# A change to a kernel

A Trainium2 kernel in raw Bass. Each change is traced through the code before it is run; then its result is given, and at the end why.

## The inputs

From the reference program:

~~~python
D_MODEL = 1024
BATCH = 1
SEQ = 512
DEPTH = 2
GRID_W = 64
CTX_LEN = 256
N_HEADS = 8
QK_NOPE = 64
QK_ROPE = 32
V_HEAD = 64
Q_LORA = 384
KV_LORA = 256
W_ATTN_IN = Q_LORA + KV_LORA + QK_ROPE
ATTN_SCALE = 1.0 / math.sqrt(QK_NOPE + QK_ROPE)
Q_BLOCK = 128
ROPE_THETA = 10000.0
FOURIER_GROUPS = 6
FOURIER_GROUP_W = 64
W_FOURIER = FOURIER_GROUPS * FOURIER_GROUP_W
SSM_GROUP_W = 16
SSM_GROUPS = 24
SSM_STATE = 64
W_SSM = SSM_GROUPS * SSM_GROUP_W
W_IN = W_ATTN_IN + W_FOURIER + W_SSM
N_BRANCH = 3
D_FF = 4 * D_MODEL
EPS = 1e-6
kernel_name = "hybrid_mla_fnet_s5_prefix_block"
~~~

The reference program's inputs, by name, type and shape:

~~~text
x: float32 [1, 512, 1024]
c: float32 [1, 1024]
ctx: float32 [1, 256, 1024]
c_ctx: float32 [1024]
ada_w: float32 [2, 1024, 6144]
ada_b: float32 [2, 6144]
ln1: float32 [2, 1024]
ln2: float32 [2, 1024]
w_in: float32 [2, 1024, 1440]
q_norm: float32 [2, 384]
w_uq: float32 [2, 384, 768]
kv_norm: float32 [2, 256]
w_ukv: float32 [2, 256, 1024]
ssm_a_re: float32 [2, 2, 24, 64]
ssm_a_im: float32 [2, 2, 24, 64]
ssm_log_step: float32 [2, 2, 24]
ssm_b_re: float32 [2, 2, 24, 64, 16]
ssm_b_im: float32 [2, 2, 24, 64, 16]
ssm_c_re: float32 [2, 2, 24, 16, 64]
ssm_c_im: float32 [2, 2, 24, 16, 64]
ssm_d: float32 [2, 384]
w_glu: float32 [2, 384, 384]
b_glu: float32 [2, 384]
w_br_attn: float32 [2, 512, 1024]
w_br_fourier: float32 [2, 384, 1024]
w_br_ssm: float32 [2, 384, 1024]
w_gate: float32 [2, 1024, 3072]
b_gate: float32 [2, 3072]
w_out: float32 [2, 1024, 1024]
w_mlp1: float32 [2, 1024, 4096]
w_mlp2: float32 [2, 4096, 1024]
final_norm: float32 [1024]
~~~

## The kernel

This version passes the check below. Parts that the changes do not touch are left out, as marked.

~~~python
from contextlib import ExitStack
import numpy as np
import concourse.bass as bass
from concourse import mybir
F32 = mybir.dt.float32
F32R = mybir.dt.float32r
ALU = mybir.AluOpType
ACT = mybir.ActivationFunctionType
AXX = mybir.AxisListType.X
P = 128
D = 1024
KD = D // P
LAT, CTX = 512, 256
TOK = LAT + CTX
DEPTH = 2
HEADS = 8
NOPE, ROPE, VH = 64, 32, 64
# ... lines 18 to 20 left out
GROUPS, GP, NS = 24, 16, 64
CH = 8
NC = TOK // CH
NCL, NCC = LAT // CH, CTX // CH
SCAN_NORM = 12
SCAN_SPLIT = 44
SCAN_EARLY = 64
EPS = 1e-6
N_IN, N_GATES, N_BRANCH, N_OUT, QUARTERS = 12, 24, 10, 8, 4
GATES, BRANCHES = N_IN, N_IN + N_GATES
# ... lines 31 to 37 stand in the diff
    gates = [("gate", k) for k in range(1, N_GATES)]
    return (gates[:before - 1] + [("y", i) for i in range(3)] + gates[before - 1:before - 1 + between]
            + [("glu", o) for o in range(3)] + gates[before - 1 + between:-1]
            + [("key", 0), ("query", 0), ("query", 1), gates[-1]])
RAW_SLOTS, W_SLOTS = 2, 4
ADA_TILES = 48
ADA_BLOCKS = ADA_TILES // 8
ADA_FIRST, ADA_MIXER = 2, ADA_BLOCKS
S5_PARTS = 6
SG = GROUPS // S5_PARTS
MLP_ADA, MLP_IN, MLP_OUT = 3, 24, 40
# ... lines 49 to 52 left out
class Signal:
    def __init__(self, sem, book):
        self.sem, self.book, self.new = sem, book, {}
        self.n, self.body, self.first = 0, None, 0
    def mark(self, key, by=1):
        self.n += by
        self.new[key] = (self.n, self.body)
        return by
    def at(self, key, turn=0):
        n, body = self.book.get(key, (1, None))
        if body is not None:
            n = turn * self.book["loop", body] + n
        return n
    def start_loop(self, name):
        self.body, self.first = name, self.n
    def end_loop(self, turns):
        k = self.n - self.first
# ... lines 70 to 72 left out
def build(nc, A, out, book):
    ctx = ExitStack()
    with ctx:
        BASE = 1152
        EXTRA, CONST = BASE, BASE + 15744
        RING = CONST + 8640
        HREG = RING + (RAW_SLOTS + 2 * W_SLOTS) * KD * P * 4
        REST = HREG + 2 * KD * TOK * 4
        def at(name, off, shape, dt=F32):
            return nc.alloc_sbuf_tensor_at(name, shape, dt, offset=off)
# ... lines 83 to 115 left out
        hh = at("hh", HREG, [P, KD, TOK], F32R)
        hl = at("hl", HREG + KD * TOK * 4, [P, KD, TOK], F32R)
        def rest(name, off, shape, dt=F32):
            return at(name, REST + off, shape, dt)
# ... lines 120 to 126 left out
        gt = at("gt", EXTRA, [P, 3, TOK])
        gl = (at("gl0", EXTRA, [P, 3, TOK]), at("gl1", HREG + 36864, [P, 3, TOK]))
# ... lines 129 to 135 left out
        toep = rest("toep", 67584, [P, GROUPS, P])
        wglu = rest("wglu", 79872, [P, 3, 3 * P])
        pq = rest("pq", 49152, [P, TOK // P, 3, 2 * P])
        dft_l = rest("dft_l", 89088, [P, LAT // P, 2, LAT])
        dft_c = rest("dft_c", 105472, [P, CTX // P, 2, CTX])
        c64 = rest("c64", 109568, [P, 2 * P])
# ... lines 142 to 148 stand in the diff
        oal = rest("oal", 89088 + 12288, [P, 4, TOK], F32R)
        mh = rest("mh", 0, [P, KD, TOK], F32R)
        ml = rest("ml", 24576, [P, KD, TOK], F32R)
        acc = rest("acc", 73728, [P, TOK])
        tmp = rest("tmp", 76800, [P, TOK])
        mf = rest("mf", 79872, [P, 2, TOK])
        osh = at("osh", HREG, [P, 3, TOK], F32R)
        osl = at("osl", HREG + 9216, [P, 3, TOK], F32R)
        ofh = at("ofh", HREG + 18432, [P, 3, TOK], F32R)
        ofl = at("ofl", HREG + 27648, [P, 3, TOK], F32R)
# ... lines 159 to 171 left out
        xo = rest("xo", 73728, [P, KD, LAT])
# ... lines 173 to 182 left out
        L0.bbz = at("bbz0", EXTRA + 9216, [P, 2, 2, GROUPS, GP])
        L0.bin = [rest(f"bin0{j}", 39936 + 4096 * j, [P, 2, SG, CH, GP]) for j in range(2)]
        L0.t_in = [rest("t_in00", 79872, [P, SG * CH * GP]), at("t_in01", EXTRA + 4096, [P, SG * CH * GP])]
        L0.cz = [rest(f"cz0{j}", 55296 + 5120 * j, [P, 2, SG, CH + 2, GP]) for j in range(2)]
        L0.t_out = [at(f"t_out0{j}", EXTRA + 4096 + 2560 * j, [P, SG * (CH + 2) * GP]) for j in range(2)]
# ... lines 188 to 197 left out
        L1.bbz = rest("bbz1", W + 18432, [P, 2, 2, GROUPS, GP])
        L1.vsb = rest("vsb1", W + 24576, [P, 2, 15 * GP])
        L1.p_out = at("p_out1", EXTRA + 8192, [P, CH + 2, 2, GROUPS])
        L1.p_in = at("p_in1", EXTRA + 10112, [P, CH, 2, GROUPS])
        binT = at("binT", EXTRA + 11648, [P, SG, 2, P])
        first_at = ([HREG + 4096 * j for j in (0, 1, 2, 6, 7, 8)] + [EXTRA, REST + 82944]
# ... lines 204 to 210 stand in the diff
        rows_mlp = rest("rows_mlp", W + 26496, [P, 256])
        ps = ctx.enter_context(nc.psum_tensor("ps", [P, 4, 1024], F32))
        def dram(name, shape):
            return nc.dram_tensor(name, shape, F32, kind="Internal").ap()
        bin_d = dram("bin_d", (P, GROUPS * 2 * P))
        cout_d = dram("cout_d", (DEPTH, P, GROUPS * 2 * P))
# ... lines 217 to 219 left out
        g_d = (dram("g_d0", (N_GATES, P, TOK)), dram("g_d1", (N_GATES, P, LAT)))
        x_d = dram("x_d", (P, KD, TOK))
        signals = []
        def signal(name):
            signals.append(Signal(ctx.enter_context(nc.semaphore(name)), book.setdefault(name, {})))
# ... lines 225 to 229 left out
        ada_used = signal("ada_used")
        ada_row = signal("ada_row")
        ada_turned = signal("ada_turned")
# ... lines 233 to 236 left out
        w_used = signal("w_used")
# ... lines 238 to 301 left out
        v_act = signal("v_act")
# ... lines 303 to 305 left out
        exp_ready = signal("exp_ready")
        rsum_ready = signal("rsum_ready")
        p_ready = signal("p_ready")
        pt_done = signal("pt_done")
        pt_evac = signal("pt_evac")
        pv_done = signal("pv_done")
        oh_ready = signal("oh_ready")
        ol_ready = signal("ol_ready")
        os_hi = signal("os_hi")
        os_lo = signal("os_lo")
        g_ready = signal("g_ready")
        g_stored = [signal(f"g_stored{u}") for u in range(3)]
        gl_in = [signal(f"gl_in{u}") for u in range(2)]
        br_done = signal("br_done")
        br_dve = signal("br_dve")
# ... lines 321 to 334 left out
        def product(pe, p, w, kts, xh, xl, n, first, last):
            ins = None
            for i, (kw, kx) in enumerate(kts):
                for j, (ww, xx) in enumerate(((whi, xh), (whi, xl), (wlo, xh))):
                    for a, b in spans(n):
                        ins = pe.matmul(ps[:, p % 4, a:b], ww[:, w % W_SLOTS, kw * P:(kw + 1) * P],
                                        xx[:, kx, a:b], start=(first and i == 0 and j == 0),
                                        stop=(last and i == len(kts) - 1 and j == 2))
            return ins
        def product_step(pe, p, w, k, xh, xl, n):
# ... lines 345 to 350 stand in the diff
            pe.wait_ge(sq_used.sem, sq_used.at((key, KD - 1)))
            for b in range(n // P):
                ins = pe.matmul(ps[:, 3, 2 * b:2 * b + 2], sqa[:, b * P:b * P + P], ones[:, 0:2], start=True, stop=True)
            ins.then_inc(sq_summed.sem, sq_summed.mark(key))
            pe_spread(pe, key, n)
        def pe_spread(pe, key, n):
# ... lines 357 to 361 left out
        def ada_home(i):
            if i < ADA_FIRST:
                o = ps[:, 2, 512 * i:512 * i + 512]
                return o[:, 0:256], rows_first[:, i], o[:, 256:272]
            if i < ADA_MIXER:
                return ps[:, 3, 768:1024], rows_mixer[:, :], ps[:, 3, 768:784]
            c = 256 + 16 * (i - ADA_MIXER)
            return ps[:, 3, 0:256], rows_mlp[:, :], ps[:, 3, c:c + 16]
        def ada_slot(s):
            if s < 8 * ADA_FIRST:
# ... lines 372 to 378 stand in the diff
            i, u = divmod(s, 8)
            sums = ada_home(i)[0]
            w, slot = ada_slot(s)
            pe.wait_ge(ada_full[slot].sem, ada_full[slot].at(s | 1 if s < 8 * ADA_FIRST else s))
            for j in range(4):
                ins = pe.matmul(sums[32 * j:32 * j + 32], svec[:, u, :], w[:, 256 * j:256 * j + 256],
                                start=(u == 0), stop=(u == 7))
            ins.then_inc(ada_used.sem, ada_used.mark(s))
        def pe_turn(pe, i):
# ... lines 388 to 392 left out
            ins.then_inc(ada_turned.sem, ada_turned.mark(i))
        def act_rows(act, i):
            sums, rows, _ = ada_home(i)
            act.wait_ge(ada_used.sem, ada_used.at(8 * i + 7))
            if i > ADA_FIRST:
                act.wait_ge(ada_turned.sem, ada_turned.at(i - 1))
            act.copy(rows, sums).then_inc(ada_row.sem, ada_row.mark(i))
        def dve_ada(dve, i):
            l, b = divmod(i, ADA_BLOCKS)
            o = ada_home(i)[2].rearrange("p (q j c) -> p q j c", q=2, c=2)
            dve.wait_ge(ada_turned.sem, ada_turned.at(i))
# ... lines 404 to 407 left out
        def dve_gain(dve, l, w, k0, k1):
            r0 = ada_tile((1, 4)[w], k0)
            dve.scalar_tensor_tensor(gain[:, l, w, k0:k1], ada[:, l, r0:r0 + k1 - k0, :], 1.0,
                                     ln[:, l, w, k0:k1].unsqueeze(2).to_broadcast([P, k1 - k0, 2]),
                                     ALU.add, ALU.mult).then_inc(ada_ready.sem, ada_ready.mark(("gain", l, w, k0)))
            dve.wait_ge(ada_ready.sem, ada_ready.at(("gain", l, w, k0)))
# ... lines 414 to 419 left out
        def pe_half(pe, l, h):
# ... lines 421 to 424 left out
            elif h >= 2:
# ... lines 426 to 431 left out
        def pe_kernels(pe, l, c):
# ... lines 433 to 435 left out
            elif c >= 2:
# ... lines 437 to 445 left out
        def act_half(act, l, h):
# ... lines 447 to 454 left out
            act.copy(o.rearrange("p g r s -> p (g r s)"), half_bank(l, h)).then_inc(
# ... lines 456 to 460 left out
        def act_kernels(act, l, c):
# ... lines 462 to 465 left out
            act.copy(s5[l].vsb[:, u, :], kernel_bank(l, c)).then_inc(prep_act.sem, prep_act.mark((l, "v", c)))
        def store_outputs(sp, l, c):
            u = c % 2
            sp.wait_ge(prep_dve.sem, prep_dve.at((l, "out", c)))
            sp.dma_start(cout_d[l].rearrange("p (r g s) -> p r g s", r=2, g=GROUPS)[:, :, SG * c:SG * c + SG, :],
                         s5[l].cz[u][:, :, :, 1:CH + 1, :].rearrange("p r g a b -> p r g (a b)")).then_inc(
                             c_stored[u].sem, c_stored[u].mark((l, c), 16))
        def store_kernels(sp, l, c):
            u = c % 2
            sp.wait_ge(prep_act.sem, prep_act.at((l, "v", c)))
            for j in range(SG):
                v = s5[l].vsb[32 * j:32 * j + GP, u, 0:P]
                window = bass.AP(v.tensor, v.offset, [v.ap[0], (GP, CH), (1, P)])
                sp.dma_start(toep_d[l].rearrange("(r p) g f -> p r g f", p=GP)[:, :, SG * c + j, :], window).then_inc(
# ... lines 480 to 490 left out
        def pe_layer(pe, l):
            n, ncl = (TOK, NC) if l == 0 else (LAT, NCL)
            t0 = l * N_TILES
            full = [(k, k) for k in range(KD)]
            def tile(i, p):
                wait_w(pe, t0 + i)
                product(pe, p, t0 + i, full, hh, hl, TOK if i < 6 else n, True, True).then_inc(
                    w_used.sem, w_used.mark(t0 + i))
            def first_tiles(tiles, k):
                pe.wait_ge(lo_ready.sem, lo_ready.at((l, 1, k)))
                for i in tiles:
                    ins = product_step(pe, i, t0 + i, k, hh, hl, TOK)
                    if k == KD - 1:
                        ins.then_inc(w_used.sem, w_used.mark(t0 + i))
# ... lines 505 to 515 left out
            if l == 0:
                wait_w(pe, t0)
                wait_w(pe, t0 + 1)
                for k in range(KD // 2):
                    first_tiles(range(2), k)
                    pe_ada(pe, 8 + 2 * k)
                    pe_ada(pe, 9 + 2 * k)
# ... lines 523 to 528 left out
            else:
                for i in range(3):
                    wait_w(pe, t0 + i)
# ... lines 532 to 607 left out
            for tab, a, e, b0, nb in ((dft_l, 0, LAT, 0, 4),) + ((dft_c, LAT, TOK, 4, 2),) * (n > LAT):
# ... lines 609 to 654 left out
            for s, (what, k) in enumerate(order):
# ... lines 656 to 659 left out
                elif order[s - 4][0] == "gate":
                    pe.wait_ge(g_ready.sem, g_ready.at((l, order[s - 4][1])))
                elif order[s - 4][0] == "y":
                    pe.wait_ge(y_evac.sem, y_evac.at((l, order[s - 4][1])))
                elif order[s - 4][0] == "glu":
# ... lines 665 to 667 left out
                elif what == "y":
# ... lines 669 to 674 left out
                elif what == "glu":
# ... lines 676 to 680 left out
                            ins = pe.matmul(ps[:, p, a:b], wglu[:, i, k * P:k * P + P], yg[:, i, a:b],
                                            start=(i == 0), stop=(i == 2))
                    ins.then_inc(glu_done.sem, glu_done.mark((l, k)))
                elif what == "key":
                    pe.wait_ge(pw_in[0].sem, pw_in[0].at((l, 0)))
                    pe.wait_ge(sn_scale.sem, sn_scale.at((l, 0)))
# ... lines 687 to 693 stand in the diff
                    project_q(h2, 1)
                pe.wait_ge(ropes.sem, ropes.at(("q", l, h2, 0, 2)))
                pe.wait_ge(q_act.sem, q_act.at((l, h2, 0)))
# ... lines 697 to 703 stand in the diff
                        pe.wait_ge(ropes.sem, ropes.at(("q", l, h2, 1, 2)))
                        pe.wait_ge(q_act.sem, q_act.at((l, h2, 1)))
                    if u >= 2:
                        pe.wait_ge(exp_ready.sem, exp_ready.at((l, h2, u - 2)))
                    keys = spans(TOK) if b < 4 else [(512, 768)]
                    for a, e in keys:
# ... lines 710 to 726 stand in the diff
                    pe.wait_ge(ol_ready.sem, ol_ready.at((l, h2 - 1)))
                project_v(h2)
                scores(1)
# ... lines 730 to 737 stand in the diff
                    pe.wait_ge(p_ready.sem, p_ready.at((l, h2, u)))
                    if u >= 1:
                        pe.wait_ge(pt_evac.sem, pt_evac.at((l, h2, u - 1)))
                    kb = range(6) if b < 4 else range(4, 6)
                    if h2 == 0 and u == 0:
                        pe.wait_ge(g_ready.sem, g_ready.at((l, N_GATES - 1)))
# ... lines 744 to 781 stand in the diff
            pe.wait_ge(br_dve.sem, br_dve.at((l, KD - 1, 1)))
            for k in range(KD):
                pe.wait_ge(msplit_l.sem, msplit_l.at((l, k)))
                for m in range(3):
                    ins = product_step(pe, m, w + m, k, mh, ml, n)
                    if k == KD - 1:
                        ins.then_inc(w_used.sem, w_used.mark(w + m))
            for m in range(3, N_OUT):
                wait_w(pe, w + m)
                pe.wait_ge(x_add.sem, x_add.at((l, m - 3)))
                product(pe, m % 3, w + m, full, mh, ml, n, True, True).then_inc(w_used.sem, w_used.mark(w + m))
            pe_norm(pe, (l, 2), n)
            pe.wait_ge(x_add.sem, x_add.at((l, KD - 1)))
            base = t0 + MLP
            for t in range(QUARTERS * 16):
                q, m = divmod(t, 16)
                pairs = mlp_pairs(l)
                if t >= pairs:
                    pq_, pm = divmod(t - pairs, 16)
# ... lines 801 to 805 left out
                if t == 2:
                    for k in range(KD):
                        pe.wait_ge(lo_ready.sem, lo_ready.at((l, 2, k)))
                        for i in range(3):
                            ins = product_step(pe, i, base + i, k, hh, hl, n)
                            if k == KD - 1:
                                ins.then_inc(w_used.sem, w_used.mark(base + i))
                elif t > 2 and m < KD:
                    product(pe, t % pairs, base + t, full, hh, hl, n, True, True).then_inc(
                        w_used.sem, w_used.mark(base + t))
                elif m == KD:
# ... lines 817 to 819 left out
                    ins.then_inc(w_used.sem, w_used.mark(base + t))
                elif m > KD:
                    product(pe, t % pairs, base + t, full, midh, midl, n, True, True).then_inc(
                        w_used.sem, w_used.mark(base + t))
                if l == 0:
                    step = t - MLP_ADA
                    if 0 < step <= ADA_TILES and step % 8 == 0:
                        pe_turn(pe, ADA_MIXER + step // 8 - 1)
                    if 0 <= step < ADA_TILES:
                        pe_ada(pe, ADA_TILES + step)
# ... lines 830 to 839 left out
        block = ctx.enter_context(nc.Block())
        @block.tensor
        def _(pe):
            pe.wait_ge(ident_in.sem, ident_in.at(0))
            pe.wait_ge(silu_ready.sem, silu_ready.at(0))
            for k in range(KD):
# ... lines 846 to 850 left out
                pe_ada(pe, k)
# ... lines 852 to 860 left out
        @block.sync
        def _(sp):
            def load_ada(step):
                w, slot = ada_slot(step)
                sp.dma_start(w[:], A["ada_w"][step]).then_inc(ada_full[slot].sem, ada_full[slot].mark(step, 16))
            def load_w(t):
                if t >= RAW_SLOTS:
                    sp.wait_ge(w_split.sem, 2 * (t - RAW_SLOTS + 1))
                sp.dma_start(raw[:, t % RAW_SLOTS, :], w_main[t]).then_inc(raw_full[t % RAW_SLOTS].sem, 16)
            for step in range(KD):
                load_ada(step)
            load_w(0)
            load_w(1)
            for step in range(KD, 2 * KD):
                load_ada(step)
            for t in range(2, n_all):
                load_w(t)
                for what, c in FIRST_STORES.get(t, ()):
                    (store_outputs if what == "out" else store_kernels)(sp, 0, c)
                late = t - (MLP + MLP_OUT + 6)
                if 0 <= late < 2 * S5_PARTS and late % 2 == 0:
                    store_outputs(sp, 1, late // 2)
                    store_kernels(sp, 1, late // 2)
                if t == BRANCHES + W_SLOTS + RAW_SLOTS - 1:
                    for u in range(3):
# ... lines 886 to 893 stand in the diff
                    if step == 0:
                        sp.wait_ge(br_dve.sem, br_dve.at((0, KD - 2, 2)))
                    if step >= 2:
                        sp.wait_ge(ada_used.sem, ada_used.at(ADA_TILES + step - 2))
                    load_ada(ADA_TILES + step)
        @block.gpsimd
        def _(pool):
            def split(t0, u, i):
                pool.wait_ge(raw_full[u % 2].sem, i * 32 + 16 * (u // 2 + 1))
                if t0:
                    pool.wait_ge(w_used.sem, i * 4 + (u - 3))
# ... lines 905 to 915 left out
        def act_squares(act, key, n):
            l, w = key
            for k in range(KD):
                if w == 2:
                    act.wait_ge(x_add.sem, x_add.at((l, k)))
                elif l:
                    act.wait_ge(x_add.sem, x_add.at((l - 1, "mlp", QUARTERS - 1, k)))
                elif k % 2 == 0:
# ... lines 924 to 941 left out
        def act_hi(act, l, w, n, k):
            at_ = ada_tile(0 if w == 1 else 3, k)
            act.wait_ge(nt_ready.sem, nt_ready.at((l, w, k)))
            for s, (a, b) in enumerate(spans(n)):
                ins = act.activation(hh[:, k, a:b], nt[:, k % 2, a:b], ACT.Identity, bias=ada[:, l, at_, s:s + 1])
            ins.then_inc(hi_ready.sem, hi_ready.mark((l, w, k)))
        def act_layer(act, l):
            n, ncl = (TOK, NC) if l == 0 else (LAT, NCL)
# ... lines 950 to 966 left out
            def evacuate(i, dst, p):
                act.wait_ge(w_used.sem, w_used.at(l * N_TILES + i))
                m = TOK if i < 6 else n
                act.copy(dst[:, 0:m], pair(p, m)).then_inc(in_act.sem, in_act.mark((l, i)))
# ... lines 971 to 999 left out
            act.wait_ge(w_used.sem, w_used.at(l * N_TILES + 5))
            act.copy(kk[64:128, 1, :], ps[64:128, 2, 0:TOK]).then_inc(in_act.sem, in_act.mark((l, 5)))
            if l == 0:
                act_kernels(act, 0, 1)
            for q in range(6):
                act.wait_ge(bu_done.sem, bu_done.at((l, q)))
                for ri in range(2):
                    v = ps[0:64, 3 - q % 2, ri * 512:ri * 512 + 4 * NC].rearrange("p (g c) -> p g c", c=NC)
                    o = ss[0:64, :, ri, 4 * q:4 * q + 4].rearrange("p j g -> p g j")
                    act.copy(o[:, :, 1 + NCC:1 + NC], v[:, :, 0:NCL])
                    ins = act.copy(o[:, :, 1:1 + NCC], v[:, :, NCL:NC])
# ... lines 1011 to 1029 left out
            act.activation(rs_q[:, 0:n], ps[:, 2, 0:n], ACT.Sqrt, bias=eps_col[:, 0:1], scale=1.0 / (KQ * P)).then_inc(
                sn_root.sem, sn_root.mark((l, 0)))
            evacuate(10, zf[:, 1], 0)
            evacuate(11, zf[:, 2], 1)
            def gate(k, p):
                m, j = divmod(k, 3)
# ... lines 1036 to 1042 stand in the diff
                act.dma_start(g_d[l][k], gt[:, k % 3, 0:n]).then_inc(
                    g_stored[k % 3].sem, g_stored[k % 3].mark((l, k), 16))
            for j in range(2):
                act.wait_ge(c_stored[j].sem, c_stored[j].at((l, S5_PARTS - 2 + j)))
                act.wait_ge(v_stored[j].sem, v_stored[j].at((l, S5_PARTS - 2 + j)))
            gate(0, 3)
            act.wait_ge(sn_scale.sem, sn_scale.at((l, 1)))
            for b in range(n // P):
                act.wait_ge(fr_a.sem, fr_a.at((l, b)))
                act.copy(pq[:, b, :, :].rearrange("p i c -> p (i c)"), ps[:, (2, 0)[b % 2], 0:768]).then_inc(
# ... lines 1053 to 1060 left out
            if n > LAT:
                act.wait_ge(fr_tab.sem, fr_tab.at((l, 3)))
                load_outputs(1)
            for i in range(3):
                act.wait_ge(fr_b.sem, fr_b.at((l, i)))
                act.copy(of[:, i, 0:n], ps[:, (3, 1, 2)[i], 0:n]).then_inc(fr_evac.sem, fr_evac.mark((l, i)))
            for j in range(2 if n > LAT else 1, 3):
# ... lines 1068 to 1070 left out
            def states_early():
                act.wait_ge(scan.sem, scan.at((l, SCAN_EARLY - 1)))
                if l == 0:
                    act.copy(o[0:64, NCL:NC], v[0:64, 0:NCC])
                ins = act.copy(o[0:64, 0:SCAN_EARLY - NCC], v[0:64, NCC:SCAN_EARLY])
                if l:
                    ins = act.copy(o[64:128, NC - SCAN_EARLY:NCL], v[64:128, SCAN_EARLY - 1:NC - 1 - NCL:-1])
# ... lines 1078 to 1082 left out
            def states_late():
                act.wait_ge(scan.sem, scan.at((l, NC - 1)))
                act.copy(o[0:64, SCAN_EARLY - NCC:NCL], v[0:64, SCAN_EARLY:NC]).then_inc(
# ... lines 1086 to 1104 left out
            def copy_keys(h2, p=2):
                act.wait_ge(k_done.sem, k_done.at((l, h2)))
                act.copy(kk[0:64, 0, :], ps[0:64, p, 0:TOK])
                act.copy(kk[0:64, 1, :], ps[64:128, p, 0:TOK]).then_inc(k_act.sem, k_act.mark((l, h2)))
            def copy_query(h2, j, p):
                act.wait_ge(q_done.sem, q_done.at((l, h2, j)))
                act.copy(qq[0:64, j, 0:n], ps[0:64, p, 0:n]).then_inc(q_act.sem, q_act.mark((l, h2, j)))
            order = slots(l)
            y0, glu0 = order.index(("y", 0)), order.index(("glu", 0))
            for s, (what, k) in enumerate(order):
# ... lines 1115 to 1121 left out
                elif what == "gate":
# ... lines 1123 to 1131 left out
                elif what == "glu":
                    act.wait_ge(glu_done.sem, glu_done.at((l, k)))
                    if k == 0:
                        act.wait_ge(gelu.sem, gelu.at((l, 2)))
                    act.activation(yp[:, k, 0:n], ps[:, p, 0:n], ACT.Sigmoid, bias=b_glu[:, l, k:k + 1]).then_inc(
                        glu_sig.sem, glu_sig.mark((l, k)))
                elif what == "key":
                    act.wait_ge(os_ready.sem, os_ready.at((l, 2)))
# ... lines 1140 to 1152 stand in the diff
                        act.wait_ge(v_done.sem, v_done.at((l, h2 - 1)))
                    act.dma_start(pws[(h2 + 1) % 2][:, :], A["w_pair"][l, h2 + 1]).then_inc(
                        pw_in[(h2 + 1) % 2].sem, pw_in[(h2 + 1) % 2].mark((l, h2 + 1), 16))
                if h2:
# ... lines 1157 to 1163 stand in the diff
                        act.wait_ge(pt_done.sem, pt_done.at((l, h2, u - 3)))
                    a = 0 if units[u][1] < 4 else 512
                    act.activation(pr[:, u % 3, a:TOK], ps[:, u % 2, a:TOK], ACT.Exp,
                                                      bias=nmx[:, u % 4:u % 4 + 1], scale=SCALE,
                                                      accum_out=sm[:, u % 4:u % 4 + 1]).then_inc(
                                                          exp_ready.sem, exp_ready.mark((l, h2, u)))
                exponent(0)
                act.wait_ge(v_done.sem, v_done.at((l, h2)))
                act.copy(vv[:].rearrange("p b v -> p (b v)"), ps[:, 3, 0:TOK]).then_inc(v_act.sem, v_act.mark((l, h2)))
                for u, (j, b) in enumerate(units):
                    if u + 1 < len(units):
                        exponent(u + 1)
                    if h2 == 1 and u < 6:
# ... lines 1177 to 1198 stand in the diff
            for m in range(KD):
                act.wait_ge(m_ready.sem, m_ready.at((l, m)))
                act.mul(mh[:, m, 0:n], mf[:, m % 2, 0:n], 0.5).then_inc(msplit_h.sem, msplit_h.mark((l, m)))
                if m + 2 < KD:
                    act.dma_start(gl[m % 2][:, :, 0:n], g_d[l][3 * m + 6:3 * m + 9].rearrange("j p t -> p j t")).then_inc(
                        gl_in[m % 2].sem, gl_in[m % 2].mark((l, m + 2), 16))
# ... lines 1205 to 1207 left out
            for t in range(QUARTERS * 16):
                q, m = divmod(t, 16)
                if m < KD:
                    act.wait_ge(w_used.sem, w_used.at(base + t))
# ... lines 1212 to 1218 left out
                if l == 0:
# ... lines 1220 to 1225 left out
                    step = t - MLP_ADA
                    if 0 <= step < ADA_TILES and step % 8 == 7:
                        act_rows(act, ADA_MIXER + step // 8)
# ... lines 1229 to 1239 left out
        @block.scalar
        def _(act):
# ... lines 1242 to 1262 left out
            act_squares(act, (DEPTH, 1), LAT)
            act_root(act, (DEPTH, 1), LAT)
# ... lines 1265 to 1284 left out
        def dve_norm(dve, l, w, n, first=0, last=KD):
            def lo(k):
                dve.wait_ge(hi_ready.sem, hi_ready.at((l, w, k)))
                at_ = ada_tile(0 if w == 1 else 3, k)
                for s, (a, b) in enumerate(spans(n)):
# ... lines 1290 to 1292 left out
            for k in range(first, last):
                if k >= 2:
                    dve.wait_ge(lo_ready.sem, lo_ready.at((l, w, k - 2)))
                for s, (a, b) in enumerate(spans(n)):
# ... lines 1297 to 1299 left out
                if k > first:
# ... lines 1301 to 1313 left out
        def dve_layer(dve, l):
            n, ncl = (TOK, NC) if l == 0 else (LAT, NCL)
            order = slots(l)
            def inputs(i):
                dve.wait_ge(w_used.sem, w_used.at(l * N_TILES + i))
# ... lines 1319 to 1358 left out
            def steps(first, last):
                for c in range(first, last):
# ... lines 1361 to 1412 left out
            nq = n // P
            dve.wait_ge(os_ready.sem, os_ready.at((l, 2)))
            for h2 in range(4):
                for j in range(2):
                    dve.wait_ge(q_done.sem, q_done.at((l, h2, j)))
                    if j or h2:
# ... lines 1419 to 1425 stand in the diff
                    c = u % 4
                    dve.tensor_reduce(mx[:, c:c + 1], ps[:, u % 2, (0 if b < 4 else 512):TOK],
                                                         AXX, ALU.max).then_inc(
                                                             max_ready.sem, max_ready.mark((l, h2, u)))
                    dve.wait_ge(max_ready.sem, max_ready.at((l, h2, u)))
# ... lines 1431 to 1434 left out
                for u, (j, b) in enumerate(units):
                    dve.wait_ge(exp_ready.sem, exp_ready.at((l, h2, u)))
# ... lines 1437 to 1443 left out
                    if u + 2 < len(units):
                        maximum(u + 2)
                    if h2 == 2 and u < 6:
                        hi, lo, src = ((osh, osl, osm), (ofh, ofl, of))[u // 3]
                        dve.wait_ge(os_hi.sem, os_hi.at((l, u)))
                        dve.tensor_tensor(lo[:, u % 3, 0:n], src[:, u % 3, 0:n], hi[:, u % 3, 0:n].bitcast(F32),
                                          ALU.subtract).then_inc(os_lo.sem, os_lo.mark((l, u)))
                dve.wait_ge(oh_ready.sem, oh_ready.at((l, h2)))
                if l == 0:
                    dve_ada(dve, ADA_FIRST + h2)
                    if h2 == 2:
                        dve_gain(dve, 0, 1, 0, KD)
                dve.tensor_tensor(oal[:, h2, 0:n], ps[:, 3, 0:n], oah[:, h2, 0:n].bitcast(F32),
                                                    ALU.subtract).then_inc(ol_ready.sem, ol_ready.mark((l, h2)))
# ... lines 1458 to 1461 left out
            def branch_ready(m, j):
                b = 10 * m + ENDS[j]
                if b % 8 == 7:
                    dve.wait_ge(w_used.sem, w_used.at(l * N_TILES + BRANCHES + b // 8))
                else:
                    dve.wait_ge(br_done.sem, br_done.at((l, m, j)))
            for m in range(KD):
                dve.wait_ge(gl_in[m % 2].sem, gl_in[m % 2].at((l, m)))
                for j in range(3):
# ... lines 1471 to 1475 left out
                    dve.scalar_tensor_tensor((acc, tmp, tmp)[j][:, 0:n], gl[m % 2][:, j, 0:n], 1.0,
                                             pair(3 * m + j, n), ALU.add, ALU.mult).then_inc(
                                                 br_dve.sem, br_dve.mark((l, m, j)))
                    if j == 1:
                        dve.wait_ge(br_dve.sem, br_dve.at((l, m, 1)))
# ... lines 1481 to 1484 left out
                    if j == 2:
                        dve.wait_ge(br_dve.sem, br_dve.at((l, m, 2)))
# ... lines 1487 to 1489 left out
            def residual(m, p, row):
                for s, (a, b) in enumerate(spans(n)):
# ... lines 1492 to 1496 left out
            for m in range(KD):
                dve.wait_ge(w_used.sem, w_used.at(l * N_TILES + OUTS + m))
# ... lines 1499 to 1506 left out
            for t in range(QUARTERS * 16):
                q, m = divmod(t, 16)
# ... lines 1509 to 1518 left out
                else:
                    m -= KD
                    dve.wait_ge(w_used.sem, w_used.at(base + t))
# ... lines 1522 to 1524 left out
                if l == 0:
# ... lines 1526 to 1534 left out
                    if t == MLP_ADA + ADA_TILES + 2:
                        for i in range(ADA_MIXER, 2 * ADA_BLOCKS):
# ... lines 1537 to 1546 left out
        def tt(dve, o, a, b, op, key=None):
            steps_done[0] += 1
            do(dve, dve.tensor_tensor(o, a, b, op), key or ("step", steps_done[0]))
        def ts(dve, o, a, c1, c2, op1, op2=None):
            steps_done[0] += 1
            do(dve, dve.tensor_scalar(o, a, c1, c2, op1, op2) if op2 else dve.tensor_scalar(o, a, c1, c2, op1),
               ("step", steps_done[0]))
        def stt(dve, o, a, c, b, op1, op2, key=None):
            steps_done[0] += 1
            do(dve, dve.scalar_tensor_tensor(o, a, c, b, op1, op2), key or ("step", steps_done[0]))
# ... lines 1557 to 1585 left out
        def powers(dve, l):
# ... lines 1587 to 1596 left out
            for by in (1, 2, 4):
                src, dst, f = pw8[:, 1:1 + by], pw8[:, 1 + by:1 + 2 * by], pw8[:, by]
                br, bi = (f[:, c].unsqueeze(1).to_broadcast([P, by, GROUPS]) for c in range(2))
                ta, tb = (v[:, 0:by * GROUPS].rearrange("p (a b) -> p a b", b=GROUPS) for v in (t1, t2))
                cmul(dve, dst[:, :, 0], dst[:, :, 1], src[:, :, 0], src[:, :, 1], br, bi, ta, tb)
# ... lines 1602 to 1660 left out
        @block.vector
        def _(dve):
# ... lines 1663 to 1677 left out
            invert(dve, (DEPTH, 1), LAT)
            for k in range(KD):
                dve.scalar_tensor_tensor(xo[:, k, :], x[:, k, 0:LAT], fnorm[:, k:k + 1],
                                                            ps[:, 3, 0:LAT], ALU.mult, ALU.mult).then_inc(
# ... lines 1682 to 1684 left out
def lay_out(inp):
# ... lines 1686 to 1688 left out
    rows = np.concatenate([a["x"][0], a["ctx"][0]], 0)
    t = {"x_t": f(rows.T.reshape(KD, P, TOK).transpose(1, 0, 2))}
    t["cvec"] = f(np.stack([a["c"][0], a["c_ctx"]], -1).reshape(KD, P, 2).transpose(1, 0, 2))
# ... lines 1692 to 1700 left out
    t["ln"] = f(np.stack([cols(a["ln1"]), cols(a["ln2"])], 2))
    t["fnorm"] = f(cols(a["final_norm"]))
    t["qkn"] = f(np.concatenate([cols(a["q_norm"]), cols(a["kv_norm"])], -1))
# ... lines 1704 to 1707 left out
    main, pairs = [], []
    for l in range(L):
        w = a["w_in"][l]
        r0 = QL + KVL
        kr = w[:, r0:r0 + ROPE]
        kr = np.concatenate([kr, kr[:, swap]], 1)
        f0, s0 = r0 + ROPE, r0 + ROPE + 384
# ... lines 1715 to 1723 stand in the diff
        for q in range(QUARTERS):
            main.append(w1[q * KD:(q + 1) * KD])
            main.append(w2[:, :, q * D:(q + 1) * D])
        q = a["w_uq"][l].reshape(QL, HEADS, NOPE + ROPE)
        q = np.concatenate([q, q[:, :, NOPE:][:, :, swap]], 2)
        kv = a["w_ukv"][l].reshape(KVL, HEADS, NOPE + VH)
        for h in range(0, HEADS, 2):
# ... lines 1731 to 1733 left out
            pairs.append(np.concatenate([*qt, kt, vt], 1))
    t["w_main"] = f(np.concatenate(main))
    t["w_pair"] = f(np.stack(pairs).reshape(L, HEADS // 2, P, 1280))
    t["w_glu"] = f(np.stack([a["w_glu"][l].reshape(3, P, 384).transpose(1, 0, 2).reshape(P, -1) for l in range(L)]))
    la = []
    for l in range(L):
        re, im = (a[n][l].transpose(0, 2, 1).reshape(P, GROUPS) for n in ("ssm_a_re", "ssm_a_im"))
        st = np.broadcast_to(a["ssm_log_step"][l][:, None, :], (2, NS, GROUPS)).reshape(P, GROUPS)
        la.append(np.stack([re, im, st], 1))
    t["ssm_a"] = f(np.stack(la))
    t["ssm_b"] = f(np.stack([a[n].transpose(0, 1, 3, 2, 4).reshape(L, P, GROUPS, GP)
                             for n in ("ssm_b_re", "ssm_b_im")], 2))
    t["ssm_c"] = f(np.stack([a[n].transpose(0, 1, 4, 2, 3).reshape(L, P, GROUPS, GP)
# ... lines 1747 to 1750 left out
    pos = np.arange(LAT)
    ang = np.concatenate([(pos // 64).astype(np.float32)[:, None] * inv, (pos % 64).astype(np.float32)[:, None] * inv], 1)
    tab = np.zeros((P, TOK), np.float32)
    tab[64:96] = 1.0
    tab[64:80, :LAT] = tab[80:96, :LAT] = np.cos(ang).T
    tab[96:112, :LAT], tab[112:128, :LAT] = -np.sin(ang).T, np.sin(ang).T
# ... lines 1757 to 1760 left out
    for name, n in (("dft_l", LAT), ("dft_c", CTX)):
        c, s = dft(n)
        m = np.stack([c, -s], 1) / np.sqrt(n)
# ... lines 1764 to 1766 left out
    t["c64"] = f((np.concatenate([np.kron(eye, c), np.kron(eye, s)], 1) / 8.0).astype(np.float32))
    return t
def kernel(**inputs):
# ... lines 1770 to 1773 left out
    for _ in range(2):
        nc = bacc.Bacc("TRN2", target_bir_lowering=False, num_devices=1, dynamic_dma_scratch_size=1024)
        aps = {k: nc.dram_tensor(f"in_{k}", v.shape, F32, kind="ExternalInput").ap() for k, v in arrays.items()}
        out = nc.dram_tensor("out_t", (P, KD, LAT), F32, kind="ExternalOutput").ap()
# ... lines 1778 to 1780 left out
    return np.ascontiguousarray(y.transpose(2, 1, 0).reshape(1, LAT, D))
~~~

## The check

Each version is built for the chip and then run in the instruction-level simulator with its race detector on. The run must end, and the outputs must be finite and agree with the reference within bounds. A version can fail by a data race, a semaphore race, a deadlock, NaN or inf, wrong values, a read of memory that it has not written, or a refusal by the build. The simulator fills memory that was never written with NaN and refuses most reads of bytes that still belong to an earlier tile.

## Change 1, to the kernel above

~~~diff
--- before.py
+++ after.py
@@ -31,7 +31,7 @@
 OUTS = BRANCHES + N_BRANCH
 MLP = OUTS + N_OUT
 N_TILES = MLP + QUARTERS * 16
-ENDS = (3, 6, 9)
+ENDS = (2, 5, 9)
 TURN = (0, 3, 1, 2)
 def slots(l):
     before, between = ((6, 3), (14, 4))[l]
@@ -142,7 +142,7 @@
         qq = rest("qq", 49152, [P, 2, TOK])
         vv = rest("vv", 55296, [P, TOK // P, P])
         pr = rest("pr", 58368, [P, 3, TOK])
-        pt = rest("pt", 67584, [P, TOK // P, LAT])
+        pts = (rest("pt0", 67584, [P, 2, TOK // P, 2 * P]), at("pt1", HREG + 36864, [P, 2, TOK // P, 2 * P]))
         pws = (rest("pw0", 30720, [P, 1280]), rest("pw1", 79872, [P, 1280]))
         rt = rest("rt", 84992, [P, TOK])
         oah = rest("oah", 89088, [P, 4, TOK], F32R)
@@ -204,7 +204,7 @@
                     + [HREG + 4096 * j for j in (3, 4, 5, 9, 10, 11)] + [REST + 105472, REST + 109568])
         ada_first = [at(f"ada_first{j}", o, [P, D]) for j, o in enumerate(first_at)]
         ada_mixer = [at(f"ada_mixer{j}", o, [P, D]) for j, o in enumerate(
-            [EXTRA + 4096 * j for j in range(3)] + [HREG + 36864 + 4096 * j for j in range(3)])]
+            [EXTRA + 4096 * j for j in range(3)] + [REST + 35840])]
         ada_mlp = [at(f"ada_mlp{j}", EXTRA + 4096 * j, [P, D]) for j in range(2)]
         rows_first = rest("rows_first", 7168, [P, 2, 256])
         rows_mixer = at("rows_mixer", EXTRA + 12288, [P, 256])
@@ -345,6 +345,8 @@
             return product(pe, p, w, [(k, k)], xh, xl, n, k == 0, k == KD - 1)
         def mlp_pairs(l):
             return 3 if l == 0 else 4
+        def pt_slot(l, h2, g):
+            return ((TOK if l == 0 else LAT) // 256 * h2 + g + 1) % 2
         def wait_w(pe, t):
             pe.wait_ge(w_split.sem, 2 * (t + 1))
         def pe_norm(pe, key, n):
@@ -372,7 +374,7 @@
                 return ada_first[s], s // 2
             s -= 8 * ADA_FIRST
             if s < 8 * (ADA_MIXER - ADA_FIRST):
-                return ada_mixer[s % 6], s % 6
+                return ada_mixer[s % 4], s % 4
             s -= 8 * (ADA_MIXER - ADA_FIRST)
             return ada_mlp[s % 2], s % 2
         def pe_ada(pe, s):
@@ -687,7 +689,32 @@
                     project_k(0, p)
                 elif what == "query":
                     project_q(0, k, range(KQ), p)
+            def branch(seq):
+                m, j = divmod(seq, 3)
+                p = seq % 4
+                xs = ([(osh, osl, k) for k in range(3)], [(ofh, ofl, k) for k in range(3)],
+                      [(oah, oal, k) for k in range(4)])[j]
+                if seq >= 4:
+                    pe.wait_ge(br_dve.sem, br_dve.at((l, (seq - 4) // 3, (seq - 4) % 3)))
+                elif seq == 0:
+                    pe.wait_ge(exp_ready.sem, exp_ready.at((l, 3, 2 * nq - 1)))
+                    pe.wait_ge(os_lo.sem, os_lo.at((l, 5)))
+                elif seq == 2:
+                    pe.wait_ge(ol_ready.sem, ol_ready.at((l, 3)))
+                first = ENDS[j] + 1 - len(xs)
+                for i, (xh, xl, k) in enumerate(xs):
+                    b = 10 * m + first + i
+                    t = t0 + BRANCHES + b // 8
+                    if b % 8 == 0:
+                        wait_w(pe, t)
+                    ins = product(pe, p, t, [(b % 8, k)], xh, xl, n, i == 0, i == len(xs) - 1)
+                    if b % 8 == 7:
+                        ins.then_inc(w_used.sem, w_used.mark(t))
+                    elif i == len(xs) - 1:
+                        ins.then_inc(br_done.sem, br_done.mark((l, m, j)))
             nq = n // P
+            groups = nq // 2
+            units = [(j, b) for b in range(nq) for j in range(2)]
             for h2 in range(4):
                 if h2:
                     project_k(h2)
@@ -697,7 +724,6 @@
                 pe.wait_ge(k_act.sem, k_act.at((l, h2)))
                 if h2 == 0:
                     pe.wait_ge(ropes.sem, ropes.at(("k", l, 3)))
-                units = [(j, b) for j in range(2) for b in range(nq)]
                 def scores(u):
                     j, b = units[u]
                     if u == 1:
@@ -710,17 +736,21 @@
                         ins = pe.matmul(ps[:, u % 2, a:e], qq[0:96, j, b * P:b * P + P], kk[0:96, j, a:e],
                                         start=True, stop=True)
                     ins.then_inc(sc_done.sem, sc_done.mark((l, h2, u)))
-                def mix(u):
-                    j, b = units[u]
-                    if u == 3:
-                        pe.wait_ge(v_act.sem, v_act.at((l, h2)))
-                    pe.wait_ge(pt_evac.sem, pt_evac.at((l, h2, u)))
-                    o = ps[j * VH:(j + 1) * VH, 3, 0:512] if b == 3 else ps[j * VH:(j + 1) * VH, 3, 512:768]
-                    kb = range(6) if b < 4 else range(4, 6)
+                def mix(g, third):
+                    kb = range(6) if g < 2 else range(4, 6)
+                    if third == 0:
+                        if g == 0:
+                            pe.wait_ge(v_act.sem, v_act.at((l, h2)))
+                        pe.wait_ge(pt_evac.sem, pt_evac.at((l, h2, 4 * g + 3)))
                     for c in kb:
-                        ins = pe.matmul(o, vv[:, c, j * VH:(j + 1) * VH], pt[:, c, 0:(512 if b == 3 else 256)],
-                                        start=(c == kb[0]), stop=(c == 5))
-                    ins.then_inc(pv_done.sem, pv_done.mark((l, h2, j, b)))
+                        if c // 2 != third:
+                            continue
+                        for j in range(2):
+                            ins = pe.matmul(ps[j * VH:(j + 1) * VH, 3, 256 * g:256 * g + 256],
+                                            vv[:, c, j * VH:(j + 1) * VH], pts[pt_slot(l, h2, g)][:, j, c, :],
+                                            start=(c == kb[0]), stop=(c == 5))
+                    if third == 2:
+                        ins.then_inc(pv_done.sem, pv_done.mark((l, h2, g)))
                 modulation = ADA_FIRST + h2 if l == 0 else None
                 scores(0)
                 if h2:
@@ -730,8 +760,8 @@
                 for u, (j, b) in enumerate(units):
                     if u + 2 < len(units):
                         scores(u + 2)
-                    if u and units[u - 1][1] in (3, 5):
-                        mix(u - 1)
+                    if u >= 5 and (u - 5) % 4 < 3:
+                        mix((u - 5) // 4, (u - 5) % 4)
                     if h2 < 3 and u >= len(units) - 2:
                         pe.wait_ge(exp_ready.sem, exp_ready.at((l, h2, len(units) - 2)))
                         project_q(h2 + 1, 0, range(u - len(units) + 2, u - len(units) + 3))
@@ -744,38 +774,21 @@
                     for c in kb:
                         ins = pe.transpose(ps[:, 2, c * P:c * P + P], pr[:, u % 3, c * P:c * P + P], ident[:, :])
                     ins.then_inc(pt_done.sem, pt_done.mark((l, h2, u)))
-                    if l == 0 and 6 <= u < 10:
-                        for s in range(2 * u - 12, 2 * u - 10):
-                            pe_ada(pe, 8 * modulation + s)
+                    if l == 0 and 2 <= u < 10:
+                        if u == 2:
+                            pe.wait_ge(v_act.sem, v_act.at((l, h2)))
+                        pe_ada(pe, 8 * modulation + u - 2)
                 if h2 < 3:
                     project_q(h2 + 1, 0, range(2, KQ))
+                else:
+                    branch(0)
                 if l == 0:
                     pe_turn(pe, modulation)
-                mix(len(units) - 1)
-            def branch(m, j, p, xs):
-                first = ENDS[j] + 1 - len(xs)
-                for i, (xh, xl, k) in enumerate(xs):
-                    b = 10 * m + first + i
-                    t = t0 + BRANCHES + b // 8
-                    if b % 8 == 0:
-                        wait_w(pe, t)
-                    ins = product(pe, p, t, [(b % 8, k)], xh, xl, n, i == 0, i == len(xs) - 1)
-                    if b % 8 == 7:
-                        ins.then_inc(w_used.sem, w_used.mark(t))
-                    elif i == len(xs) - 1:
-                        ins.then_inc(br_done.sem, br_done.mark((l, m, j)))
-            for m in range(KD):
-                for j in range(3):
-                    seq = 3 * m + j
-                    if seq >= 4:
-                        pe.wait_ge(br_dve.sem, br_dve.at((l, (seq - 4) // 3, (seq - 4) % 3)))
-                    elif seq == 0:
-                        pe.wait_ge(exp_ready.sem, exp_ready.at((l, 3, 2 * nq - 1)))
-                        pe.wait_ge(pt_evac.sem, pt_evac.at((l, 3, 2 * nq - 1)))
-                        pe.wait_ge(ol_ready.sem, ol_ready.at((l, 3)))
-                        pe.wait_ge(os_lo.sem, os_lo.at((l, 5)))
-                    branch(m, j, seq % 4, ([(oah, oal, k) for k in range(4)], [(osh, osl, k) for k in range(3)],
-                                           [(ofh, ofl, k) for k in range(3)])[j])
+                for third in range(3):
+                    if third == 2 or groups == 2:
+                        mix(groups - 1, third)
+            for seq in range(1, 3 * KD):
+                branch(seq)
             w = t0 + OUTS
             for m in range(3):
                 wait_w(pe, w + m)
@@ -886,8 +899,8 @@
                         sp.wait_ge(g_stored[u].sem, g_stored[u].at((0, N_GATES - 3 + u)))
                     sp.wait_ge(w_used.sem, w_used.at(BRANCHES - 1))
                     for step in range(8 * ADA_FIRST, 8 * ADA_MIXER):
-                        if step >= 8 * ADA_FIRST + 6:
-                            sp.wait_ge(ada_used.sem, ada_used.at(step - 6))
+                        if step >= 8 * ADA_FIRST + 4:
+                            sp.wait_ge(ada_used.sem, ada_used.at(step - 4))
                         load_ada(step)
                 step = t - (MLP + MLP_ADA + 2)
                 if t < N_TILES and 0 <= step < ADA_TILES:
@@ -1036,7 +1049,7 @@
                 act.wait_ge(w_used.sem, w_used.at(l * N_TILES + GATES + k))
                 if k >= 3:
                     act.wait_ge(g_stored[k % 3].sem, g_stored[k % 3].at((l, k - 3)))
-                b = (0, 2, 1)[j]
+                b = (2, 1, 0)[j]
                 act.activation(gt[:, k % 3, 0:n], pair(p, n), ACT.Tanh, bias=b_gate[:, l, b * KD + m:b * KD + m + 1],
                                scale=0.5).then_inc(g_ready.sem, g_ready.mark((l, k)))
                 act.wait_ge(g_ready.sem, g_ready.at((l, k)))
@@ -1140,13 +1153,14 @@
                     copy_keys(0, p)
                 elif what == "query":
                     copy_query(0, k, p)
-            def load_gates():
-                for i in range(3):
-                    act.wait_ge(g_stored[i].sem, g_stored[i].at((l, N_GATES - 3 + i)))
-                for m in range(2):
-                    act.dma_start(gl[m][:, :, 0:n], g_d[l][3 * m:3 * m + 3].rearrange("j p t -> p j t")).then_inc(
-                        gl_in[m].sem, gl_in[m].mark((l, m), 16))
+            def load_gates(m):
+                act.dma_start(gl[m][:, :, 0:n], g_d[l][3 * m:3 * m + 3].rearrange("j p t -> p j t")).then_inc(
+                    gl_in[m].sem, gl_in[m].mark((l, m), 16))
             nq = n // P
+            groups = nq // 2
+            units = [(j, b) for b in range(nq) for j in range(2)]
+            for i in range(3):
+                act.wait_ge(g_stored[i].sem, g_stored[i].at((l, N_GATES - 3 + i)))
             for h2 in range(4):
                 if h2 < 3:
                     if h2:
@@ -1157,7 +1171,6 @@
                     copy_query(h2, 0, 0)
                     copy_keys(h2)
                     copy_query(h2, 1, 1)
-                units = [(j, b) for j in range(2) for b in range(nq)]
                 def exponent(u):
                     act.wait_ge(nmax_ready.sem, nmax_ready.at((l, h2, u)))
                     if u >= 3:
@@ -1177,22 +1190,26 @@
                         hi, src = ((osh, osm), (ofh, of))[u // 3]
                         act.copy(hi[:, u % 3, 0:n], src[:, u % 3, 0:n]).then_inc(os_hi.sem, os_hi.mark((l, u)))
                     act.wait_ge(pt_done.sem, pt_done.at((l, h2, u)))
-                    q0 = (b % 4) * P
-                    if b in (0, 4) and u:
-                        head, block = (j - 1, nq - 1) if b == 0 else (j, 3)
-                        act.wait_ge(pv_done.sem, pv_done.at((l, h2, head, block)))
+                    q0 = (b % 2) * P
+                    g = b // 2
+                    if u % 4 == 0 and groups * h2 + g >= 2:
+                        before, done = divmod(groups * h2 + g - 2, groups)
+                        act.wait_ge(pv_done.sem, pv_done.at((l, before, done)))
                     k0 = 0 if b < 4 else 4
-                    act.copy(pt[:, k0:6, q0:q0 + P],
+                    act.copy(pts[pt_slot(l, h2, g)][:, j, k0:6, q0:q0 + P],
                                               ps[:, 2, k0 * P:TOK].rearrange("p (k q) -> p k q", q=P)).then_inc(
                                                   pt_evac.sem, pt_evac.mark((l, h2, u)))
-                    if l == 0 and u == 9:
+                    if l == 0 and u == 10:
                         act_rows(act, ADA_FIRST + h2)
                     if h2 == 3 and l and u == 1:
-                        load_gates()
-                if h2 == 3 and l == 0:
-                    act.wait_ge(ada_turned.sem, ada_turned.at(ADA_MIXER - 1))
-                    load_gates()
-                act.wait_ge(pv_done.sem, pv_done.at((l, h2, 1, 3 if nq == 4 else 5)))
+                        load_gates(0)
+                if h2 == 3:
+                    act.wait_ge(pv_done.sem, pv_done.at((l, 3, groups - 2)))
+                    load_gates(1)
+                    if l == 0:
+                        act.wait_ge(ada_turned.sem, ada_turned.at(ADA_MIXER - 1))
+                        load_gates(0)
+                act.wait_ge(pv_done.sem, pv_done.at((l, h2, groups - 1)))
                 act.copy(oah[:, h2, 0:n], ps[:, 3, 0:n]).then_inc(oh_ready.sem, oh_ready.mark((l, h2)))
             act.wait_ge(oh_ready.sem, oh_ready.at((l, 3)))
             act.dma_start(x[:, :, :], A["x_t"] if l == 0 else x_d).then_inc(x_in.sem, x_in.mark(("out", l), 16))
@@ -1419,7 +1436,7 @@
                         dve.wait_ge(ropes.sem, ropes.at(("q", l, h2 - (1 - j), 1 - j, 2)))
                     p = j if h2 else TURN[order.index(("query", j)) % 4]
                     rotate(dve, ps[:, p, :], (qq[:, j],), rt, n, ("q", l, h2, j))
-                units = [(j, b) for j in range(2) for b in range(nq)]
+                units = [(j, b) for b in range(nq) for j in range(2)]
                 def maximum(u):
                     j, b = units[u]
                     dve.wait_ge(sc_done.sem, sc_done.at((l, h2, u)))
@@ -1715,9 +1732,9 @@
         w = np.concatenate([w[:, s0:], w[:, QL:r0], kr, kr, w[:, :QL], w[:, f0:s0]], 1)
         main.append(tiles(w))
         g = tiles(a["w_gate"][l])
-        main.append(np.stack([g[b * KD + m] for m in range(KD) for b in (0, 2, 1)]))
+        main.append(np.stack([g[b * KD + m] for m in range(KD) for b in (2, 1, 0)]))
         ba, bf, bs = (tiles(a[n][l]) for n in ("w_br_attn", "w_br_fourier", "w_br_ssm"))
-        br = np.concatenate([np.concatenate([ba[m], bs[m], bf[m]], 1) for m in range(KD)], 1)
+        br = np.concatenate([np.concatenate([bs[m], bf[m], ba[m]], 1) for m in range(KD)], 1)
         main.append(br.reshape(P, N_BRANCH, D).transpose(1, 0, 2))
         main.append(tiles(a["w_out"][l]))
         w1, w2 = tiles(a["w_mlp1"][l]), tiles(a["w_mlp2"][l])
~~~

### Trace

1. The hunks, in order.
- `ENDS` becomes (2, 5, 9): block ends for the three branches.
- `pt` becomes two buffers: `pt0` at REST+67584 and `pt1` at HREG+36864, each `[P, 2, 6, 256]`.
- `ada_mixer` falls from six slots to four, the fourth at REST+35840; `ada_slot` uses `s % 4`.
- `pt_slot(l, h2, g)` is added.
- PE: `branch(seq)` moves up; `units` becomes b-major; `mix(g, third)` replaces `mix(u)`; `pe_ada` runs one step a unit for u = 2..9; `branch(0)` goes into the tail of head 3.
- SP: the ada distance falls from 6 to 4.
- ACT: gate order (2, 1, 0), `load_gates(m)`, a new `pv_done` wait, `act_rows` at u = 10.
- DVE: `units`. Host: gate and branch weights are reordered.

2. Space. `pt0` is 2\*6\*256\*4 = 12288 bytes, so it ends at 79872, where `pw1` begins. `pt1` ends at HREG+49152, which is REST (2\*8\*768\*4 = 49152). The `o*` buffers end at HREG+27648+9216 = 36864, so `pt1` overlaps only the end of `hl` and `gl1`. The fourth ada slot covers REST+35840..39936, starting where `pw0` ends (30720+5120). Other owners of that range stand in lines left out; no printed tensor overlaps it during the mixer.

3. Is `hl` still read when `pt1` is first written? ACT evaluates every gate behind `w_used.at(l * N_TILES + GATES + k)`, the last being the last slot, before head 0. These are the last products on `hl` before the MLP norm. Closed.

4. Slots. For l = 0, groups = 3 and `pt_slot` = (3\*h2 + g + 1) % 2, alternating over a running index G. ACT waits, at u % 4 == 0 and G >= 2, on `pv_done` of G-2: for h2 = 1, g = 0, G = 3, G-2 = 1, giving head 0, group 1. Head 3's last is G = 11, slot 0. For l = 1 the last is G = 7, also slot 0. So slot 1 holds group `groups - 2`, and `load_gates(1)` waits exactly for its `pv_done` before the DMA overwrites it. Closed.

5. Scores. New units are (0,0), (1,0), (0,1), (1,1), ... so u = 1 is the first to read `qq[:, 1]`. `if u == 1:` already waits on `ropes` and `q_act` for query 1. Closed.

6. Trips of the unit loop for l = 0, nq = 6, 12 units. `if u >= 5 and (u - 5) % 4 < 3` calls `mix(0,0)`, `mix(0,1)`, `mix(0,2)` at u = 5, 6, 7, and `mix(1,0..2)` at u = 9, 10, 11. Group 0 waits on `pt_evac` 3, group 1 on 7, both under `third == 0`. ACT writes group 0 at units 0..3 and group 1 at 4..7, so those waits cover every tile read.

7. Trip for group 2, l = 0. After the loop: `if third == 2 or groups == 2: mix(groups - 1, third)`. With groups = 3 only third 2 runs, as `kb` is `range(4, 6)` and both c give c // 2 == 2. But the line `pe.wait_ge(pt_evac.sem, pt_evac.at((l, h2, 4 * g + 3)))` stands under `if third == 0:`. So `mix(2, 2)` never waits for `pt_evac` (l=0, h2, 11). Is another wait equal to it?
- The last transpose, u = 11, waits on `pt_evac` 10 only.
- Then head 0 to 2 runs `project_q(h2 + 1, 0, range(2, KQ))`. The printed wait for that projection is `exp_ready` of unit 10, before evacuation 11 in ACT's order.
- Head 3 runs `branch(0)`, which waits on `exp_ready` 11 and `os_lo` 5. ACT issues `exponent(11)` at u = 10, before the copy of unit 11; `os_lo` belongs to head 2.
- `pe_turn`'s lines are left out, but it takes only the block index `i`. The `ada_row` it would need is raised by `act_rows` at u = 10, before the copy of unit 11.
None of the printed waits covers it.

8. The two accesses. ACT at u = 11, (j, b) = (1, 5), q0 = 128, copies into `pts[slot][:, 1, 4:6, 128:256]` after waiting for PE's `pt_done` 11. PE then, in `mix(2, 2)`, for j = 1 and c = 4, 5 reads `pts[slot][:, 1, c, 0:256]` as the moving operand. The halves 128:256 are the same bytes. PE and ACT are separate engines, and the Trainium skill's architecture overview says that engines synchronize only through semaphores; intervening work may delay PE but gives no order. The read can meet old group-0 data, or the copy in flight. Nothing orders the pair: a data race, from head 0.

9. Does l = 1 share it? groups = 2, so `mix(1, 0)` runs in the tail and waits on `pt_evac` 7. Closed for l = 1.

10. PSUM bank 3. The index-3 plane is 4 KiB: columns 0:512 and 512:1024 are two hardware banks. Groups 0 and 1 use the first; ada sums at 768:1024 use the second. The two j halves begin at partitions 0 and 64, different quadrants, so their `start` flags do not clear each other (the skill's PSUM page puts the clear at bank × quadrant). Group 2 starts in the second bank after all eight `pe_ada` steps, after the rows have been copied out. `act_rows` at u = 10 shares no hardware bank with `mix(1, .)`. `dve_ada` reads columns 768:784 only after `oh_ready`, which is behind `pv_done` of group 2. Closed.

11. `vv` and ada: `pe_ada` at u = 2 waits on `v_act`, so ACT's read of columns 0:768 is over. Closed.

12. Branches. Blocks are 0..2, 3..5, 6..9 from ends 2, 5, 9, matching host `bs, bf, ba`; gate order (2, 1, 0) is used both in the bias and in the weights. `branch(0)` and `branch(1)` overwrite planes 0 and 1 after `exp_ready` 11. `branch(2)` overwrites plane 2 after `ol_ready` 3, which follows ACT's last copy out of it. Closed.

13. Deadlock check. SP blocks at ada step 20 on `ada_used` 16; PE raises these in attention, which needs no weight that SP has yet to load. `branch(0)` needs the tile BRANCHES, loaded before the blocked loop begins. ACT's row copy at u = 10 needs `ada_used` of the step issued by PE at u = 9. No cycle is seen.

14. Weighing. Step 7 is met first and on every head of layer 0: the order is missing on every schedule, even where timing happens to give correct values. The other checked places close. The forecast is a data race between ACT's last `pts` copy and PE's `mix(2, 2)`.

Verdict before the run: it fails with a data race (chance of passing: 4 in 100).

### Result

The version failed with a data race.

~~~text
PsumBankConflict: PSUM bank conflict (core 0): Activation READ(ps) and the earlier PE WRITE(ps) both use PSUM bank 5, partitions 0-31, and nothing orders them: the earlier instruction is PE instruction #2366 and engine Activation is only synchronized with PE instructions through #2356.
Prior Instruction I-2800 :  PE Matmult out=[dt.float32@ps_set+2560:[[4096, 128], [1, 256]]] in=[dt.float32@zkv_76_set+512:[[1536, 128], [1, 256]], dt.float32@pw1_104_set+768:[[1280, 128], [1, 128]]] start_tensor_calc=True stop_tensor_calc=False tile_size=(128, 128) tile_position=(0, 0) 
Current Instruction I-13419 : ACT TensorCopy wait:S[pt_done]>=12 out=[dt.float32@pt1_102_set+2688:[[3072, 128], [256, 2], [1, 128]]] in=[dt.float32@ps_set+2560:[[4096, 128], [1, 256]]]  update:S[pt_evac]++1
~~~

## Trying a fix

Step 7 names the missing wait on `pt_evac` 11. The message shows another victim: `project_k(1)`, reading `zkv` and `pw1`, writes PSUM bank 5 behind `mix(2, 2)`, while Activation's copy after `pt_done` 12 reads it. `mix` must wait at each group's first third.

~~~diff
--- before.py
+++ after.py
@@ -739,5 +739,5 @@
                 def mix(g, third):
                     kb = range(6) if g < 2 else range(4, 6)
-                    if third == 0:
+                    if third == kb[0] // 2:
                         if g == 0:
                             pe.wait_ge(v_act.sem, v_act.at((l, h2)))
~~~

For groups 0 and 1 the condition still means third 0; for group 2 it means third 2, so PE waits on `pt_evac` 11 before reading `pts` and before the next head's `project_k`. That copy needs only `pt_done` 11, issued earlier by PE, so no cycle appears. No space or count changes. The remaining risk is a later fault in left-out lines, such as an owner of the fourth ada slot's bytes. Chance of passing: 88 in 100.

The patched version passed the check.

The run passed, so the plane 2 pair is no longer reported, and the `pts` pair, which the first message did not name, is not reported either; the patched version was not run on a chip. The patch cures the fault. Naming `project_k(1)` as the writer guesses at left-out lines, though `copy_keys` reads that plane. The change's other hunks were not tested alone.

## Why change 1 failed

The deciding rule is in the Trainium skill's PSUM page: a TensorE write and a ScalarE read on one bank and quadrant at the same time raise an error, and the reader mostly gets wrong data. With no order, a chip can meet that overlap, or PE can overwrite plane 2 before ACT has read it. Before the change, `mix(len(units) - 1)` ended each head, and its `pt_evac` wait held PE back.

The trace in hindsight. The forecast was right. Step 7 decided it. The pair in step 8, PE's read of `pts` against ACT's copy, follows from the same gap but is not the pair reported. The plane 2 write against ACT's read of plane 2 was not examined in the trace; the patched version orders both.

Step 2, "overlaps only the end of `hl` and `gl1`", is false: `first_at` also puts three `ada_first` buffers at HREG+36864, 40960 and 45056, inside `pt1`. Step 2 also leaves unnamed `ml`, printed at REST+24576..49152, which covers the fourth ada slot; PE reads `ml` at the output products, after the branches.

Step 10's "after the rows have been copied out" rests on left-out lines of `pe_turn`. The run of the patched version settles in the simulator the deadlock doubt of step 13 and, for that version, the bank doubt of step 10: there `mix(2, 2)` waits on `pt_evac` 11, which ACT raises after its row copy at u = 10. It does not show what `pe_turn` alone orders.

To carry over. When a wait is moved under a condition on a sub-step index, run that condition for the group that skips early sub-steps. Then list every later access the wait protected, including the PSUM reuse in the next head.
